# A change to a kernel

A Trainium2 kernel in Tile for eight cores. Each change is traced through the code before it is run; then its result is given, and at the end why.

## The inputs

From the reference program:

~~~python
D_MODEL = 1024
BATCH = 1
SEQ = 512
DEPTH = 2
HEAD_DIM = 64
FOX_HEADS = 8
NSA_HEADS = 8
NSA_KV_GROUPS = 2
NSA_GROUP_SIZE = NSA_HEADS // NSA_KV_GROUPS
CMP_BLOCK = 32
CMP_STRIDE = 16
SLC_BLOCK = 64
N_SELECT = 16
WINDOW = 512
Q_BLOCK = 128
POOL_WINDOWS = (2, 4, 8, 16)
POOL_GROUP = D_MODEL // len(POOL_WINDOWS)
FFN_HIDDEN = -(-8 * D_MODEL // (3 * 256)) * 256
RMS_EPS = 1e-6
NEG_INF = -1e30
BIG = 1e30
N_EVEN = (DEPTH + 1) // 2
N_ODD = DEPTH // 2
MIX_WIDTH = (FOX_HEADS + NSA_HEADS) * HEAD_DIM
KV_DIM = NSA_KV_GROUPS * HEAD_DIM
IN_SIZES = (FOX_HEADS * HEAD_DIM, FOX_HEADS * HEAD_DIM, FOX_HEADS * HEAD_DIM, FOX_HEADS,
            NSA_HEADS * HEAD_DIM, KV_DIM, KV_DIM, KV_DIM, KV_DIM, KV_DIM, KV_DIM, 3 * NSA_HEADS)
IN_COLS = sum(IN_SIZES)
kernel_name = "fox_nsa_pool_hybrid_trunk"
_drawn_inputs = setup_float32
def setup_float32(seed: int = 0) -> dict:
    key = jax.random.key(0)
    ks = jax.random.split(key, 13)
    f32 = jnp.float32
    dh = HEAD_DIM
    x = jax.random.normal(ks[0], (BATCH, SEQ, D_MODEL), f32)
    norm_g = 1.0 + 0.05 * jax.random.normal(ks[1], (DEPTH, 4, D_MODEL), f32)
    attn_w_in = jax.random.normal(ks[2], (N_EVEN, D_MODEL, IN_COLS), f32) * D_MODEL ** -0.5
    fox_b_f = jax.random.uniform(ks[3], (N_EVEN, FOX_HEADS), f32, 1.0, 4.0)
    nsa_cmp_pe = 0.1 * jax.random.normal(ks[4], (N_EVEN, 2, CMP_BLOCK, dh), f32)
    nsa_cmp_w1 = jax.random.normal(ks[5], (N_EVEN, 2, CMP_BLOCK * dh, dh), f32) * (CMP_BLOCK * dh) ** -0.5
    nsa_cmp_w2 = jax.random.normal(ks[6], (N_EVEN, 2, dh, dh), f32) * dh ** -0.5
    attn_w_out = jax.random.normal(ks[7], (N_EVEN, MIX_WIDTH, D_MODEL), f32) * MIX_WIDTH ** -0.5
    pool_w = jax.random.normal(ks[8], (N_ODD, len(POOL_WINDOWS), POOL_GROUP, POOL_GROUP), f32) * POOL_GROUP ** -0.5
    pool_scale = 1.0 + 0.1 * jax.random.normal(ks[9], (N_ODD, D_MODEL), f32)
    ffn_w_gate = jax.random.normal(ks[10], (DEPTH, D_MODEL, FFN_HIDDEN), f32) * D_MODEL ** -0.5
    ffn_w_up = jax.random.normal(ks[11], (DEPTH, D_MODEL, FFN_HIDDEN), f32) * D_MODEL ** -0.5
    ffn_w_down = jax.random.normal(ks[12], (DEPTH, FFN_HIDDEN, D_MODEL), f32) * FFN_HIDDEN ** -0.5
    return {"x": x, "norm_g": norm_g, "attn_w_in": attn_w_in, "fox_b_f": fox_b_f,
            "nsa_cmp_pe": nsa_cmp_pe, "nsa_cmp_w1": nsa_cmp_w1, "nsa_cmp_w2": nsa_cmp_w2,
            "attn_w_out": attn_w_out, "pool_w": pool_w, "pool_scale": pool_scale,
            "ffn_w_gate": ffn_w_gate, "ffn_w_up": ffn_w_up, "ffn_w_down": ffn_w_down}
def setup_float32(seed=0):
    import zlib
    import numpy as np
    out = dict(_drawn_inputs(seed))
    spreads = {}
    factors = {}
    for name, (base, spread) in spreads.items():
        noise = np.random.default_rng([zlib.crc32(name.encode()), seed]).standard_normal(out[name].shape)
        drawn = base * np.exp(spread * noise) if base else spread * noise
        out[name] = __import__('jax').numpy.asarray(drawn.astype(out[name].dtype))
    for name, factor in factors.items():
        out[name] = (out[name] * factor).astype(out[name].dtype)
    return out
def setup_inputs():
    return {k: jnp.asarray(v).astype(jnp.bfloat16) for k, v in setup_float32(0).items()}
~~~

## The kernel

This version passes the check below.

~~~python
import contextlib
import numpy as np
import ml_dtypes
from concourse import bass, mybir
from concourse.libnrt import (PhysicalAddress, get_dma_mask_from_physical, logical_to_physical_core_id)
BF = mybir.dt.bfloat16
F32 = mybir.dt.float32
A = mybir.AluOpType
ACT = mybir.ActivationFunctionType
AX = mybir.AxisListType
D = 1024
EPS = 1e-6
NEG = -1e30
def input_shard_spec():
    return {
        "ffn_w_gate": (None, None, "hbm"),
        "ffn_w_up": (None, None, "hbm"),
        "ffn_w_down": (None, "hbm", None),
    }
def _consts():
    bf = ml_dtypes.bfloat16
    p = np.arange(128)
    ident = (p[:, None] == p[None, :]).astype(np.float32)
    mask_s = np.where(p[None, :] <= p[:, None], 0.0, NEG).astype(np.float32)
    mask_t = mask_s.T.copy()
    tri = (p[:, None] <= p[None, :]).astype(np.float32)
    ones = np.ones((128, 384), np.float32)
    t = np.arange(512)
    cm_t = np.where((t[None, :] >= 16 * p[:, None] + 31) & (p[:, None] < 31), 0.0, NEG).astype(np.float32)
    n = np.arange(32)
    cm_s = np.where((t[:, None] >= 16 * n[None, :] + 31) & (n[None, :] < 31), 0.0, NEG).astype(np.float32)
    cm_s = cm_s.reshape(4, 128, 32).transpose(1, 0, 2).reshape(128, 128)
    c1 = np.concatenate([ident, mask_s, mask_t], axis=1).astype(bf)
    c2 = np.concatenate([tri, ones, cm_t, cm_s], axis=1).astype(bf)
    qx = np.zeros((64, 512), np.float32)
    qx[0] = 1.0
    qx[32] = 1.0
    kx = np.zeros((8, 64, 512 + 512 + 512 + 128), np.float32)
    for r in range(8):
        s = 2.0 ** (-(r + 1.0))
        kx[r, :, 0:512] = qx
        b = (s * t).astype(np.float32)
        hi = b.astype(bf).astype(np.float32)
        for o in (512, 1024):
            kx[r, 0, o:o + 512] = hi
            kx[r, 32, o:o + 512] = b - hi
        b = (s * (16 * n[:31] + 31)).astype(np.float32)
        hi = b.astype(bf).astype(np.float32)
        kx[r, 0, 1536:1567] = hi
        kx[r, 32, 1536:1567] = b - hi
    band = np.zeros((8, 128, 4, 128), np.float32)
    halo = np.zeros((8, 16, 4, 128), np.float32)
    for r in range(8):
        g = r // 2
        for wi, w in enumerate((2, 4, 8, 16)):
            for i in range(128):
                cnt = min(g * 128 + i + 1, w)
                for d in range(w):
                    j = i - d
                    if j >= 0:
                        band[r, j, wi, i] += 1.0 / cnt
                    elif g > 0:
                        halo[r, 16 + j, wi, i] += 1.0 / cnt
                band[r, i, wi, i] -= 1.0
    return (c1, c2, qx.astype(bf), kx.astype(bf), band.astype(bf).reshape(8, 128, 512),
            halo.astype(bf).reshape(8, 16, 512))
def _route(arm, rank_from, rank_to, limit):
    base = arm.logical - arm.logical % 8
    src = logical_to_physical_core_id(base + rank_from, arm.node_id_4, trn_type="TRN2")
    dst = logical_to_physical_core_id(base + rank_to, arm.node_id_4, trn_type="TRN2")
    full = get_dma_mask_from_physical(src, dst)
    mask, cnt = 0, 0
    for e in range(16):
        if full >> e & 1 and cnt < limit:
            mask |= 1 << e
            cnt += 1
    assert cnt == limit, (cnt, limit, hex(full))
    pa = PhysicalAddress.from_phys(dst)
    return pa.pnc, pa.rid, mask
def kernel(tc, ins, outs):
    nc = tc.nc
    V, S, G, T = nc.vector, nc.scalar, nc.gpsimd, nc.tensor
    x, win = ins["x"][0], ins["attn_w_in"][0]
    ng = ins["norm_g"]
    out = outs[0][0]
    c1, c2, qx, kx, band, halo = _consts()
    d_c1 = nc.inline_tensor(c1, name="c_1")
    d_c2 = nc.inline_tensor(c2, name="c_2")
    d_qx = nc.inline_tensor(qx, name="c_qx")
    d_kx = nc.inline_tensor(kx, name="c_kx")
    d_band = nc.inline_tensor(band, name="c_band")
    d_halo = nc.inline_tensor(halo, name="c_halo")
    groups = [list(range(8))]
    with contextlib.ExitStack() as es:
        P = es.enter_context(tc.sbuf_pool(name="sb", bufs=1))
        W = es.enter_context(tc.sbuf_pool(name="wk", bufs=2))
        H = es.enter_context(tc.sbuf_pool(name="hp", bufs=2))
        p1es = contextlib.ExitStack()
        P1 = p1es.enter_context(tc.sbuf_pool(name="p1", bufs=1))
        W1 = p1es.enter_context(tc.sbuf_pool(name="w1p", bufs=2))
        PS = es.enter_context(tc.psum_pool(name="ps", bufs=8))
        def ps(dt=F32, w=512):
            return PS.tile([128, w], dt, name="ps", tag="ps")
        last, hold = [], []
        def dma(**kw):
            with (after(last[0]) if last else contextlib.nullcontext()):
                last[:] = [nc.sync.dma_start(**kw)]
            if hold:
                tc.add_manual_dep(last[0].ins, hold.pop().ins.name,
                                  mybir.DependencyInfo(mybir.DependencyClass.Sync, mybir.DependencyReason.DATA),
                                  reason="bulk loads stay behind an exchange")
        def gate(inst):
            hold[:] = [inst]
        def after(inst):
            return tc.issue_after(inst.ins)
        xs = P1.tile([128, 4, D], BF, name="xs")
        wi = P1.tile([128, 8, 356], BF, name="wi")
        winr = win.rearrange("(k p) c -> p k c", p=128)
        def ldw(c0, src, n):
            dma(out=wi[:, :, c0:c0 + n], in_=winr[:, :, bass.ds(src, n)])
        cb = P.tile([128, 384], BF, name="cb")
        gr = P1.tile([64, 128], BF, name="gr")
        dma(out=cb[:], in_=d_c1[:, :])
        for t in range(4):
            dma(out=xs[:, t, :], in_=x[t * 128:(t + 1) * 128, :])
            if t == 0:
                dma(out=gr[:], in_=ng.rearrange("l i (k p) -> (l i k) p", p=128))
        pid = nc.sync.partition_id()
        grp4 = nc.s_assert_within(pid >> 2, 0, 1)
        grp2 = nc.s_assert_within(pid >> 1, 0, 3)
        top2 = nc.s_assert_within((pid + 2) >> 3, 0, 1)
        h64 = pid * 64
        ldw(192, nc.s_assert_within(h64 + top2 * 128 + 2056, 2056, 2632), 64)
        ldw(128, h64 + 512, 64)
        ldw(256, h64 + 1024, 64)
        ldw(320, nc.s_assert_within(pid * 32 + grp4 * 128 + 2440, 2440, 2792), 32)
        ldw(352, pid + 1536, 1)
        ldw(353, pid * 3 + 2824, 3)
        ldw(64, h64 + 1544, 64)
        ldw(0, h64, 64)
        kn = P1.tile([128, 1664], BF, name="kn")
        bfx = P1.tile([128, 1], BF, name="bfx")
        dma(out=bfx[:], in_=ins["fox_b_f"][0:1, bass.ds(pid, 1)].partition_broadcast(128).rearrange("p a b -> p (a b)"))
        dma(out=kn[0:64, :], in_=d_kx[bass.ds(pid, 1), :, :].rearrange("o p c -> p (o c)"))
        w1 = P1.tile([128, 32, 128], BF, name="w1", tag="w1")
        w2 = P1.tile([128, 192], BF, name="w2")
        G.memset(w2[:], 0.0)
        G.memset(w1[:], 0.0)
        pe = P1.tile([32, 2, 64], BF, name="pe")
        dma(out=pe[:], in_=ins["nsa_cmp_pe"][0].rearrange("k s d -> s k d"))
        q_f = P1.tile([128, 512], BF, name="q_f")
        dma(out=q_f[64:128, :], in_=d_qx[:, :])
        c2t = P1.tile([128, 1152], BF, name="c2t")
        ident = cb[:, 0:128]
        mask_s = cb[:, 128:256]
        mask_t = cb[:, 256:384]
        triones = c2t[:, 0:512]
        cm_t = c2t[:, 512:1024]
        cm_s = c2t[:, 1024:1152]
        q_n, k_s, k_w, k_c = kn[:, 0:512], kn[:, 512:1024], kn[:, 1024:1536], kn[:, 1536:1664]
        xo = P.tile([128, D], BF, name="xo")
        wo = P.tile([128, 8, D], BF, name="wo")
        gb = P.tile([128, 5, D], BF, name="gb")
        def ldg(k, src):
            dma(out=gb[:, k, :], in_=src.partition_broadcast(128))
        wg = [P.tile([128, 8, 1408], BF, name="wg0", tag="wga"), None]
        wu = [P.tile([128, 8, 1408], BF, name="wu0"), None]
        wd = [P.tile([128, 11, D], BF, name="wd0"), None]
        wp = P.tile([128, 8, 256], BF, name="wp")
        bd = P.tile([128, 4, 128], BF, name="bd")
        hb = P.tile([16, 4, 128], BF, name="hb")
        cgs = [(0, 512), (512, 512), (1024, 384)]
        FFNW = {"g": (wg, "ffn_w_gate"), "u": (wu, "ffn_w_up")}
        def ldgu(l, cg, which="gu"):
            c0, n = cgs[cg]
            for wn in which:
                w, src = FFNW[wn]
                for k in (0, 4):
                    dma(out=w[l][:, k:k + 4, c0:c0 + n],
                        in_=ins[src][l, k * 128:(k + 4) * 128, c0:c0 + n].rearrange("(k p) c -> p k c", p=128))
        def ldd(l):
            for k in range(0, 11, 2):
                n = min(2, 11 - k)
                dma(out=wd[l][:, k:k + n, :], in_=ins["ffn_w_down"][l, k * 128:(k + n) * 128, :].rearrange("(k p) c -> p k c", p=128))
        wz = P.tile([128, 512], BF, name="wz")
        V.memset(wz[:], 0.0)
        mhalf = P.tile([128, 4], F32, name="mhalf")
        G.memset(mhalf[:], -0.5)
        va = P1.tile([128, 4, 3, 65], BF, name="va")
        G.memset(va[:], 1.0)
        vc_aug = P1.tile([128, 65], BF, name="vc_aug")
        V.memset(vc_aug[:], 1.0)
        fin = P.tile([128, 3, D], BF, name="fin")
        gg = P1.tile([128, 3, 4], F32, name="gg")
        V.memset(fin[:], 0.0)
        hg = P1.tile([128, 128], BF, name="hg")
        G.memset(hg[:], 0.0)
        eA = P.tile([128, 8, 512], BF, name="eA")
        eB = P.tile([128, 8, 128], BF, name="eB")
        a2r = P.tile([128, 8, 128], BF, name="a2r")
        rcv = [P.tile([128, D], BF, name=f"rcv{l}") for l in range(2)]
        hal = P.tile([16, D], BF, name="hal")
        cc = es.enter_context(tc.collective(replica_groups=groups, shared_outs=[eA[64:128, :, :], eB[:], a2r[:], rcv[0][:], rcv[1][:], hal[:], fin[:]], sems=12))
        def warm(n, dep=None):
            pw = ps()
            for _ in range(n):
                T.matmul(pw[:], lhsT=wz[:, 0:128] if dep is None else dep, rhs=wz[:], start=True, stop=True)
        warm(6)
        ss = P1.tile([128, 4], F32, name="ss")
        rs = P1.tile([128, 4], F32, name="rs")
        gT = P.tile([128, 64], F32, name="gT")
        uT = P1.tile([128, 8, 512], BF, name="uT")
        pg_ = ps(BF, 1024)
        T.transpose(pg_[:, 0:64], gr[:], ident[0:64, 0:64])
        V.tensor_copy(gT[:], pg_[:, 0:64])
        idf = P1.tile([128, 128], F32, name="idf")
        V.tensor_copy(idf[:], ident)
        sq = []
        for t in range(4):
            jk = P1.tile([128, D], BF, name="jk", tag="jk")
            with (after(sq[-1]) if sq else contextlib.nullcontext()):
                sq.append(S.activation(out=jk[:], in_=xs[:, t, :], func=ACT.Square, scale=1.0 / 32.0, accum_out=ss[:, t:t + 1]))
        for t in range(4):
            pt = ps(BF, 1024)
            nk = 5 if t == 3 else 8
            for k in range(nk):
                T.transpose(pt[:, k * 128:(k + 1) * 128], xs[:, t, k * 128:(k + 1) * 128], ident)
            if t == 3:
                pt2 = ps(BF, 1024)
                for k in range(nk, 8):
                    T.transpose(pt2[:, k * 128:(k + 1) * 128], xs[:, t, k * 128:(k + 1) * 128], ident)
            warm((1, 1, 2, 3)[t])
            V.tensor_tensor(uT[:, 0:nk, t * 128:(t + 1) * 128], pt[:, 0:nk * 128].rearrange("p (a b) -> p a b", a=nk),
                            gT[:, 0:nk].unsqueeze(2).to_broadcast([128, nk, 128]), A.mult)
            with after(sq[3]):
                for k in range(nk, 8):
                    S.activation(out=uT[:, k, t * 128:(t + 1) * 128], in_=pt2[:, k * 128:(k + 1) * 128], func=ACT.Copy, scale=gT[:, k:k + 1])
        prev = None
        for (c0, c1_) in ((0, 2), (2, 3), (3, 4)):
            with (after(prev) if prev else contextlib.nullcontext()):
                prev = G.tensor_scalar(ss[:, c0:c1_], ss[:, c0:c1_], EPS, None, A.add)
            with after(prev):
                prev = G.tensor_tensor(rs[:, c0:c1_], ss[:, c0:c1_], mhalf[:, c0:c1_], A.pow)
        k_f = P1.tile([128, 512], BF, name="k_f")
        c_t = P1.tile([128, 544], BF, name="c_t")
        ptp = ps(BF)
        T.transpose(ptp[:, 0:32], pe[:].rearrange("p a b -> p (a b)"), ident[0:32, 0:32])
        V.tensor_copy(out=c_t[:, 512:544], in_=ptp[:, 0:32])
        rsb = P1.tile([128, 512], F32, name="rsb")
        def proj(c0):
            pp = ps()
            for k in range(8):
                T.matmul(pp[:], lhsT=wi[:, k, c0:c0 + 128], rhs=uT[:, k, :], start=k == 0, stop=k == 7)
            return pp
        prs, pk = ps(), ps()
        for k in range(8):
            T.matmul(pk[:], lhsT=wi[:, k, 128:256], rhs=uT[:, k, :], start=k == 0, stop=k == 7)
            if k == 3:
                for t in range(4):
                    T.matmul(prs[:, t * 128:(t + 1) * 128], lhsT=rs[:, t:t + 1].to_broadcast([128, 128]), rhs=idf[:], start=True, stop=True)
        S.copy(out=rsb[:], in_=prs[:])
        aS = P1.tile([128, 512], BF, name="aS")
        bS = P1.tile([128, 4, 32], BF, name="bS")
        i_aS = V.tensor_tensor(aS[64:128, :], pk[64:128, :], rsb[64:128, :], A.mult)
        inc = cc.remote_dma_broadcast_einops(eA[64:128, :, :], aS[64:128, :], remote_sem=cc.sems[10], repeat="R p f -> S p R f")
        gate(i_aS)
        for kv in range(2):
            dma(out=w1[kv * 64:(kv + 1) * 64, :, kv * 64:(kv + 1) * 64],
                in_=ins["nsa_cmp_w1"][0, kv].rearrange("(s d) o -> d s o", d=64))
        dma(out=c2t[:], in_=d_c2[:, :])
        dma(out=w2[0:64, 64:128], in_=ins["nsa_cmp_w2"][0, 0])
        dma(out=w2[64:128, 128:192], in_=ins["nsa_cmp_w2"][0, 1])
        pq = proj(0)
        V.scalar_tensor_tensor(q_n[64:128, :], pq[64:128, :], 0.125, rsb[64:128, :], A.mult, A.mult)
        qe = V.scalar_tensor_tensor(q_f[0:64, :], pq[0:64, :], 0.125, rsb[0:64, :], A.mult, A.mult)
        zz = P1.tile([128, 4, 4], F32, name="zz")
        pv = ps()
        pv3 = pv[:, 0:400].rearrange("p (t c) -> p t c", t=4)
        for t in range(4):
            for k in range(8):
                T.matmul(pv[:, t * 100:t * 100 + 100], lhsT=uT[:, k, t * 128:(t + 1) * 128], rhs=wi[:, k, 256:356], start=k == 0, stop=k == 7)
        i_bS = V.tensor_tensor(bS[:], pv3[:, :, 64:96], rs[:].unsqueeze(2).to_broadcast([128, 4, 32]), A.mult)
        inc2 = cc.remote_dma_broadcast_einops(eB[:], bS[:].rearrange("p a b -> p (a b)"), remote_sem=cc.sems[11], repeat="R p f -> S p R f")
        V.tensor_tensor(zz[:], pv3[:, :, 96:100], rs[:].unsqueeze(2).to_broadcast([128, 4, 4]), A.mult)
        V.tensor_tensor(k_f[0:64, :], pk[0:64, :], rsb[0:64, :], A.mult)
        V.tensor_tensor(va[:, :, 0, 0:64], pv3[:, :, 0:64], rs[:].unsqueeze(2).to_broadcast([128, 4, 64]), A.mult)
        z0 = P1.tile([128, 4], F32, name="z0")
        V.tensor_scalar(z0[:], zz[:, :, 0], bfx[:, 0:1], None, A.add)
        az = P1.tile([128, 4], F32, name="az")
        V.scalar_tensor_tensor(az[:], z0[:], -1.0, z0[:], A.mult, A.max)
        V.tensor_scalar(gg[:].rearrange("p b t -> p t b"), zz[:, :, 1:4], -1.0, 80.0, A.mult, A.min)
        S.activation(out=az[:], in_=az[:], func=ACT.Exp, scale=-1.0)
        S.activation(out=gg[:], in_=gg[:], func=ACT.Exp)
        S.activation(out=az[:], in_=az[:], func=ACT.Ln, bias=1.0)
        wexp = P1.tile([128, 1], F32, name="wexp")
        S.activation(out=wexp[:], in_=az[:, 0:1], func=ACT.Exp)
        V.tensor_scalar(gg[:], gg[:], 1.0, None, A.add)
        gv = nc.s_assert_within(nc.vector.partition_id() >> 2, 0, 1)
        gp = nc.s_assert_within(nc.gpsimd.partition_id() >> 2, 0, 1)
        cc.wait_inc(cc.sems[10], inc, acquire=[eA[64:128, :, :]])
        def slot(k):
            return eA[64:128, bass.ds(gv + k, 1), :].rearrange("p o f -> p (o f)")
        V.tensor_copy(k_s[64:128, :], slot(4))
        i_kw = V.tensor_copy(k_w[64:128, :], slot(6))
        gate(i_kw)
        for hf in range(2):
            dma(out=wo[hf * 64:(hf + 1) * 64, :, :],
                in_=ins["attn_w_out"][0, hf * 512:(hf + 1) * 512, :].rearrange("(r d) c -> d r c", d=64))
        dma(out=xo[:], in_=x[bass.ds(grp2 * 128, 128), :])
        ldg(0, ng[0, 1])
        ldgu(0, 0)
        dma(out=bd[:].rearrange("p a b -> p (a b)"), in_=d_band[bass.ds(pid, 1), :, :].rearrange("o p c -> p (o c)"))
        dma(out=hb[:].rearrange("p a b -> p (a b)"), in_=d_halo[bass.ds(pid, 1), :, :].rearrange("o p c -> p (o c)"))
        lf = P1.tile([128, 4], F32, name="lf")
        with after(i_kw):
            V.scalar_tensor_tensor(lf[:], z0[:], 0.0, az[:], A.min, A.subtract)
        lh = P1.tile([128, 2, 4], BF, name="lh")
        V.tensor_scalar(lh[:, 0, :], lf[:], -1.0, None, A.mult)
        V.scalar_tensor_tensor(lh[:, 1, :], lf[:], -1.0, lh[:, 0, :], A.mult, A.subtract)
        cc.wait_inc(cc.sems[11], inc2, acquire=[eB[:]])
        V.tensor_copy(c_t[0:64, 0:512], slot(0))
        V.tensor_copy(c_t[64:128, 0:512], slot(2))
        for vi in range(2):
            G.tensor_copy(va[:, :, 1 + vi, 0:64].rearrange("p t (s c) -> p s t c", s=2),
                          eB[:, bass.ds(gp * 2 + 4 * vi, 2), :].rearrange("p s (t c) -> p s t c", t=4))
        mx = P1.tile([128, 4, 4], F32, name="mx")
        nm = P1.tile([128, 4, 4], BF, name="nm")
        pTa = P1.tile([128, 4096], BF, name="pTa", tag="w1")
        pT = [[pTa[:, a * 1280 + o:a * 1280 + o + n] for (o, n) in ((0, 512), (512, 384), (896, 256), (1152, 128))] for a in range(3)]
        def s_pass(a, q, k):
            for qt in range(4):
                n = (qt + 1) * 128
                pp = ps()
                T.matmul(pp[:, 0:n], lhsT=q[:, qt * 128:n], rhs=k[:, 0:n], start=True, stop=False)
                T.matmul(pp[:, qt * 128:n], lhsT=ident, rhs=mask_s, start=False, stop=True)
                V.tensor_reduce(out=mx[:, a, qt:qt + 1], in_=pp[:, 0:n], axis=AX.X, op=A.max)
            V.tensor_scalar(nm[:, a, :], mx[:, a, :], -1.0, None, A.mult)
        def t_pass(a, q, k):
            for kt in range(4):
                n = 512 - kt * 128
                pp = ps()
                T.matmul(pp[:, 0:n], lhsT=k[:, kt * 128:(kt + 1) * 128], rhs=q[:, kt * 128:512], start=True, stop=False)
                T.matmul(pp[:, 0:128], lhsT=ident, rhs=mask_t, start=False, stop=False)
                for qt in range(kt, 4):
                    T.matmul(pp[:, (qt - kt) * 128:(qt - kt + 1) * 128], lhsT=nm[:, a, qt:qt + 1].to_broadcast([128, 128]),
                             rhs=ident, start=False, stop=qt == 3)
                S.activation(out=pT[a][kt], in_=pp[:, 0:n], func=ACT.Exp)
        s_pass(1, q_n, k_s)
        s_pass(2, q_n, k_w)
        pkv = ps()
        for s in range(32):
            T.matmul(pkv[:, 0:33], lhsT=w1[:, s, :], rhs=c_t[:, s:s + 513:16], start=s == 0, stop=s == 31)
        hb1 = P1.tile([128, 1], F32, name="hb1")
        hcv = P1.tile([128, 31], F32, name="hcv")
        c2_ = P1.tile([128, 31], F32, name="c2_")
        V.tensor_copy(hb1[:], pkv[:, 32:33])
        V.tensor_scalar(hcv[:], pkv[:, 0:31], hb1[:, 0:1], None, A.add)
        G.tensor_tensor(c2_[:], hcv[:], hcv[:], A.mult)
        G.tensor_scalar(c2_[:], c2_[:], 0.044715, 1.0, A.mult, A.add)
        G.tensor_tensor(c2_[:], c2_[:], hcv[:], A.mult)
        G.tensor_scalar(c2_[:], c2_[:], -1.5957691216057308, 80.0, A.mult, A.min)
        S.activation(out=c2_[:], in_=c2_[:], func=ACT.Exp)
        G.tensor_scalar(c2_[:], c2_[:], 1.0, None, A.add)
        V.reciprocal(c2_[:], c2_[:])
        G.tensor_tensor(hg[:, 0:31], c2_[:], hcv[:], A.mult)
        t_pass(1, q_n, k_s)
        pc = ps()
        for h in range(2):
            for t in range(4):
                T.matmul(pc[:, t * 128:512], lhsT=lh[:, h, t:t + 1].to_broadcast([128, 128]), rhs=triones[:, 0:512 - t * 128],
                         start=h == 0 and t == 0, stop=h == 1 and t == 3)
        S.copy(out=k_f[64:128, :], in_=pc[64:128, :])
        V.tensor_tensor(k_f[96:128, :], pc[96:128, :], k_f[96:128, :], A.subtract)
        t_pass(2, q_n, k_w)
        s_pass(0, q_f, k_f)
        pkc = ps()
        T.matmul(pkc[:, 0:128], lhsT=w2[:, 0:128], rhs=hg[:], start=True, stop=True)
        T.matmul(pkc[:, 128:192], lhsT=hg[:], rhs=w2[:, 128:192], start=True, stop=True)
        S.copy(out=k_c[64:128, :], in_=pkc[64:128, 0:128])
        S.copy(out=vc_aug[:, 0:64], in_=pkc[:, 128:192])
        pp = ps()
        for qt in range(4):
            T.matmul(pp[:, qt * 32:qt * 32 + 32], lhsT=q_n[:, qt * 128:(qt + 1) * 128], rhs=k_c[:, 0:32], start=True, stop=False)
            T.matmul(pp[:, qt * 32:qt * 32 + 32], lhsT=ident, rhs=cm_s[:, qt * 32:qt * 32 + 32], start=False, stop=True)
        V.tensor_reduce(out=mx[:, 3, :], in_=pp[:, 0:128].rearrange("p (a b) -> p a b", a=4), axis=AX.X, op=A.max)
        V.tensor_scalar(nm[:, 3, :], mx[:, 3, :], -1e29, -1.0, A.max, A.mult)
        a2s = P.tile([128, 8, 128], BF, name="a2s", tag="snd")
        ot = P1.tile([128, 4, 128], BF, name="ot")
        oacc = P1.tile([128, 4, 64], F32, name="oacc")
        def branch(a, vcol, gate, last):
            po = ps()
            pv3 = po[:, 0:260].rearrange("p (t c) -> p t c", t=4)
            for qt in range(4):
                if a == 3:
                    T.matmul(po[:, qt * 65:qt * 65 + 65], lhsT=pTc[:, qt * 128:(qt + 1) * 128], rhs=vc_aug[:], start=True, stop=True)
                    continue
                for kt in range(qt + 1):
                    T.matmul(po[:, qt * 65:qt * 65 + 65], lhsT=pT[a][kt][:, (qt - kt) * 128:(qt - kt + 1) * 128], rhs=va[:, kt, vcol, :],
                             start=kt == 0, stop=kt == qt)
            rq = P1.tile([128, 4], F32, name=f"rq{a}")
            if gate is None:
                V.tensor_scalar(rq[:], po[:, 64:260:65], 1e-30, None, A.max)
            else:
                V.scalar_tensor_tensor(rq[:], po[:, 64:260:65], 1e-30, gg[:, gate, :], A.max, A.mult)
            V.reciprocal(rq[:], rq[:])
            rb = rq[:].unsqueeze(2).to_broadcast([128, 4, 64])
            if a == 0:
                V.tensor_tensor(ot[:, :, 0:64], pv3[:, :, 0:64], rb, A.mult)
            elif a == 1:
                V.tensor_tensor(oacc[:], pv3[:, :, 0:64], rb, A.mult)
            else:
                tm = P1.tile([128, 4, 64], F32, name=f"tm{a}")
                V.tensor_tensor(tm[:], pv3[:, :, 0:64], rb, A.mult)
                V.tensor_tensor(ot[:, :, 64:128] if last else oacc[:], oacc[:], tm[:], A.add)
        branch(1, 1, 1, False)
        branch(2, 2, 2, False)
        pp = ps()
        T.matmul(pp[:], lhsT=k_c[:], rhs=q_n[:], start=True, stop=False)
        T.matmul(pp[:], lhsT=ident, rhs=cm_t[:], start=False, stop=False)
        for qt in range(4):
            T.matmul(pp[:, qt * 128:(qt + 1) * 128], lhsT=nm[:, 3, qt:qt + 1].to_broadcast([128, 128]), rhs=ident,
                     start=False, stop=qt == 3)
        pTc = P1.tile([128, 512], BF, name="pTc")
        S.activation(out=pTc[:], in_=pp[:], func=ACT.Exp)
        t_pass(0, q_f, k_f)
        branch(3, None, 0, True)
        branch(0, 0, None, False)
        pt = ps(BF)
        pt2 = ps(BF)
        for qt in range(4):
            T.transpose((pt, pt2)[qt // 2][:, (qt % 2) * 128:(qt % 2 + 1) * 128], ot[:, qt, :], ident)
        a2v = a2s[:].rearrange("p (q d) f -> p q d f", d=2)
        for hf, pp in ((0, pt), (1, pt2)):
            src = pp[:, 0:256].rearrange("p (q f) -> p q f", q=2).unsqueeze(2).to_broadcast([128, 2, 2, 128])
            if hf == 0:
                V.tensor_copy(a2v[:, 0:2, :, :], src)
            else:
                S.copy(out=a2v[:, 2:4, :, :], in_=src)
        inc = cc.remote_dma_broadcast_einops(a2r[:], a2s[:], remote_sem=cc.sems[0], rearrange="R p S f -> S p R f")
        cc.wait_inc(cc.sems[0], inc, acquire=[a2r[:]])
        wsil = P.tile([128, 1], F32, name="wsil")
        S.activation(out=wsil[:], in_=a2s[:, 7, 0:1], func=ACT.Silu)
        warm(7)
        p1es.close()
        P2 = es.enter_context(tc.sbuf_pool(name="p2", bufs=1, reuse_waits="tile"))
        wg[1] = P2.tile([128, 8, 1408], BF, name="wg1")
        wu[1] = P2.tile([128, 8, 1408], BF, name="wu1")
        PIECES = [(0, 512), (512, 256), (768, 256)]
        def pieces():
            return [ps() for _ in PIECES]
        def sumsq(src, n, sq):
            jk = W.tile([128, 512], BF, name="jk2")
            S.activation(out=jk[:, 0:n], in_=src, func=ACT.Square, scale=1.0 / 32.0, accum_out=sq)
        def post_norm(pm, gk, res, ce, name, hook=None, first=None):
            sm = W.tile([128, 3, 3], F32, name="sm")
            mg = W.tile([128, D], F32, name="mg", bufs=1)
            e1 = W.tile([128, 2], F32, name="e1")
            r1 = W.tile([128, 1], F32, name="r1")
            for i, (c0, n) in enumerate(PIECES):
                def make():
                    V.tensor_tensor(mg[:, c0:c0 + n], pm[i][:, 0:n], gb[:, gk, c0:c0 + n], A.mult)
                if i < 2:
                    with (after(first) if first is not None and i == 0 else contextlib.nullcontext()):
                        make()
                sumsq(pm[i][:, 0:n], n, sm[:, 0, i:i + 1])
                if i == 2:
                    make()
                jf = W.tile([128, 512], BF, name="jf")
                V.tensor_tensor_reduce(out=jf[:, 0:n], in0=mg[:, c0:c0 + n], in1=res[:, c0:c0 + n], scale=2.0 / D, scalar=0.0,
                                       op0=A.mult, op1=A.add, accum_out=sm[:, 2, i:i + 1])
                sumsq(mg[:, c0:c0 + n], n, sm[:, 1, i:i + 1])
                if i == 1:
                    G.tensor_scalar(e1[:, 0:1], sm[:, 0, 0:1], sm[:, 0, 1:2], EPS, A.add, A.add)
                if i == 2:
                    G.tensor_scalar(e1[:, 1:2], sm[:, 0, 2:3], e1[:, 0:1], None, A.add)
            G.tensor_tensor(r1[:], e1[:, 1:2], mhalf[:, 0:1], A.pow)
            ab = W.tile([128, 2], F32, name="ab")
            tq = W.tile([128, 1], F32, name="tq")
            c2 = W.tile([128, 1], F32, name="c2")
            r2 = W.tile([128, 1], F32, name="r2")
            pre = V.tensor_reduce(out=ab[:], in_=sm[:, 1:3, :], axis=AX.X, op=A.add)
            with after(pre):
                pre = V.scalar_tensor_tensor(tq[:], ab[:, 0:1], r1[:, 0:1], ab[:, 1:2], A.mult, A.add)
            with after(pre):
                pre = V.scalar_tensor_tensor(c2[:], tq[:], r1[:, 0:1], ce[:], A.mult, A.add)
            with after(pre):
                pre = V.tensor_scalar(c2[:], c2[:], EPS, None, A.max)
            G.tensor_tensor(r2[:], c2[:], mhalf[:, 0:1], A.pow)
            h = H.tile([128, D], BF, name=name, tag="h")
            for (c0, n) in PIECES:
                with after(pre):
                    pre = V.scalar_tensor_tensor(h[:, c0:c0 + n], mg[:, c0:c0 + n], r1[:, 0:1], res[:, c0:c0 + n], A.mult, A.add)
                if hook is not None and c0 == 512:
                    with after(pre):
                        pre = hook(r2)
            return h, r2, c2
        def row_scale(name):
            dg = P.tile([128, 128], BF, name=name, tag="dg")
            return dg, lambda r2: V.tensor_scalar(dg[:], ident, r2[:, 0:1], None, A.mult)
        def transposed(h, dg, gi, name):
            uu = P.tile([128, 8, 128], BF, name=name, tag="uu")
            for c in range(4):
                pt = ps()
                for k in range(2):
                    T.matmul(pt[:, k * 128:(k + 1) * 128], lhsT=h[:, (c * 2 + k) * 128:(c * 2 + k + 1) * 128], rhs=dg[:], start=True, stop=True)
                if c % 2 == 0:
                    V.tensor_tensor(uu[:, c * 2:c * 2 + 2, :], pt[:, 0:256].rearrange("p (a b) -> p a b", a=2),
                                    gT[:, gi * 8 + c * 2:gi * 8 + c * 2 + 2].unsqueeze(2).to_broadcast([128, 2, 128]), A.mult)
                else:
                    for k in range(2):
                        S.activation(out=uu[:, c * 2 + k, :], in_=pt[:, k * 128:(k + 1) * 128], func=ACT.Copy,
                                     scale=gT[:, gi * 8 + c * 2 + k:gi * 8 + c * 2 + k + 1])
            return uu
        def send(dst, src, sem, to, engines=16):
            for arm in tc.SwitchCoreId([mybir.EngineType.Pool], n=128):
                r = arm.logical % 8
                pnc, rid, mask = _route(arm, r, to(r), engines)
                cc.remote_dma(dst, src, remote_sem=sem, pid=pnc, routing_id=rid, dma_engine_mask=mask)
        def ffn(l, uu, sems, name):
            hT = P.tile([128, 11, 128], BF, name=name, tag="hT")
            for c0 in range(0, 11, 4):
                n = min(4, 11 - c0)
                pg, pu = ps(), ps()
                for (pp_, ww) in ((pg, wg[l]), (pu, wu[l])):
                    for i in range(n):
                        for k in range(8):
                            T.matmul(pp_[:, i * 128:(i + 1) * 128], lhsT=ww[:, k, (c0 + i) * 128:(c0 + i + 1) * 128],
                                     rhs=uu[:, k, :], start=k == 0, stop=k == 7)
                sg = W.tile([128, 512], BF, name="sg")
                S.activation(out=sg[:, 0:n * 128], in_=pg[:, 0:n * 128], func=ACT.Silu)
                V.tensor_tensor(hT[:, c0:c0 + n, :].rearrange("p a b -> p (a b)"), pu[:, 0:n * 128], sg[:, 0:n * 128], A.mult)
            snd = P.tile([128, D], BF, name=name + "s", tag="snd")
            pd = pieces()
            def fold(c):
                c0, n = PIECES[c]
                cc.wait_inc(sems[c], 16, acquire=[rcv[l][:, c0:c0 + n]])
                return T.matmul(pd[c][:, 0:n], lhsT=ident, rhs=rcv[l][:, c0:c0 + n], start=False, stop=True, skip_group_check=True)
            for c, (c0, n) in enumerate(PIECES):
                for i in range(11):
                    T.matmul(pd[c][:, 0:n], lhsT=hT[:, i, :], rhs=wd[l][:, i, c0:c0 + n], start=i == 0, stop=i == 10)
                    if c == 2 and i == 5:
                        fold(0)
                pre = (V.tensor_copy if c == 2 else S.copy)(snd[:, c0:c0 + n], pd[c][:, 0:n])
                send(rcv[l][:, c0:c0 + n], snd[:, c0:c0 + n], sems[c], lambda r: r ^ 1)
            fold(1)
            return pd, pre, fold(2)
        ce0 = W.tile([128, 2], F32, name="ce0")
        sumsq(xo[:, 0:512], 512, ce0[:, 0:1])
        sumsq(xo[:, 512:1024], 512, ce0[:, 1:2])
        V.tensor_scalar(ce0[:, 0:1], ce0[:, 0:1], ce0[:, 1:2], EPS, A.add, A.add)
        pm = pieces()
        for c, (c0, n) in enumerate(PIECES):
            for r in range(8):
                op = T.matmul(pm[c][:, 0:n], lhsT=a2r[:, r, :], rhs=wo[:, r, c0:c0 + n], start=r == 0, stop=r == 7)
                if c == 0 and r == 0:
                    gate(op)
        ldg(4, ins["pool_scale"][0])
        dma(out=wp[:], in_=ins["pool_w"][0].rearrange("g (k p) d -> p (g k) d", p=128))
        ldgu(0, 1)
        ldgu(0, 2)
        ldd(0)
        ldg(1, ng[0, 3])
        ldgu(1, 0, "g")
        dg, mk = row_scale("dg1")
        h1, r2, ce = post_norm(pm, 0, xo, ce0[:, 0:1], "h1", mk)
        uu = transposed(h1, dg, 2, "uu1")
        for k in range(8):
            G.tensor_tensor(wp[:, k, :], wp[:, k, :], gb[:, 4, (k // 2) * 256:(k // 2 + 1) * 256], A.mult)
        pd, pre, op = ffn(0, uu, cc.sems[1:4], "hT0")
        gate(op)
        ldgu(1, 0, "u")
        h2, r2, ce = post_norm(pd, 1, h1, ce, "h2", first=pre)
        uh = P.tile([128, D], BF, name="uh", tag="u")
        with tc.high_priority(offset=100):
            uhi = V.tensor_scalar(uh[96:128, :], h2[96:128, :], r2[96:128, 0:1], None, A.mult)
        send(hal[:], uh[112:128, :], cc.sems[4], lambda r: (r + 2) % 8, 4)
        with after(uhi):
            V.tensor_scalar(bd[:], bd[:], r2[:, 0:1], None, A.mult)
        cc.wait_inc(cc.sems[4], 4, acquire=[hal[:]])
        wd[1] = P.tile([128, 11, D], BF, name="wd1", tag="wga")
        plT = P.tile([128, 8, 128], BF, name="plT", tag="uu")
        ppl = [ps(), ps()]
        for c in range(2):
            for i in range(4):
                k = c * 4 + i
                T.matmul(ppl[c][:, i * 128:(i + 1) * 128], lhsT=h2[:, k * 128:(k + 1) * 128], rhs=bd[:, k // 2, :], start=i == 0, stop=False)
        for c in range(2):
            for i in range(4):
                k = c * 4 + i
                op = T.matmul(ppl[c][:, i * 128:(i + 1) * 128], lhsT=hal[:, k * 128:(k + 1) * 128], rhs=hb[:, k // 2, :], start=False, stop=i == 3)
                if k == 0:
                    gate(op)
            if c == 0:
                V.tensor_tensor(plT[:, 0:4, :], ppl[0][:].rearrange("p (a b) -> p a b", a=4),
                                gT[:, 32:36].unsqueeze(2).to_broadcast([128, 4, 128]), A.mult)
            else:
                for k in range(4):
                    S.activation(out=plT[:, 4 + k, :], in_=ppl[1][:, k * 128:(k + 1) * 128], func=ACT.Copy, scale=gT[:, 36 + k:37 + k])
        ldg(2, ng[1, 1])
        ldgu(1, 1)
        ldgu(1, 2)
        ldd(1)
        ldg(3, ng[1, 3])
        py = pieces()
        for g in range(4):
            o = py[(0, 0, 1, 2)[g]][:, 256:512] if g == 1 else py[(0, 0, 1, 2)[g]][:, 0:256]
            for kk in range(2):
                T.matmul(o, lhsT=plT[:, 2 * g + kk, :], rhs=wp[:, 2 * g + kk, :],
                         start=kk == 0, stop=kk == 1)
        dg, mk = row_scale("dg3")
        h3, r2, ce = post_norm(py, 2, h2, ce, "h3", mk)
        uu = transposed(h3, dg, 6, "uu3")
        pd, pre, op = ffn(1, uu, cc.sems[5:8], "hT1")
        sm = W.tile([128, 3, 3], F32, name="sm")
        mg = W.tile([128, D], F32, name="mg", bufs=1)
        e1 = W.tile([128, 2], F32, name="e1")
        for i, (c0, n) in enumerate(PIECES):
            sumsq(pd[i][:, 0:n], n, sm[:, 0, i:i + 1])
            V.tensor_tensor(mg[:, c0:c0 + n], pd[i][:, 0:n], gb[:, 3, c0:c0 + n], A.mult)
            if i == 1:
                V.tensor_scalar(e1[:, 0:1], sm[:, 0, 0:1], sm[:, 0, 1:2], EPS, A.add, A.add)
            if i == 2:
                V.tensor_scalar(e1[:, 1:2], sm[:, 0, 2:3], e1[:, 0:1], None, A.add)
        r1 = W.tile([128, 1], F32, name="r1")
        G.tensor_tensor(r1[:], e1[:, 1:2], mhalf[:, 0:1], A.pow)
        h4 = P.tile([128, 2, 512], BF, name="h4", tag="u")
        od = nc.s_assert_within(nc.vector.partition_id() & 1, 0, 1) * 512
        for c in range(2):
            off = od if c == 0 else 512 - od
            V.scalar_tensor_tensor(h4[:, c, :], mg[:, bass.ds(off, 512)], r1[:, 0:1], h3[:, bass.ds(off, 512)], A.mult, A.add)
        for arm in tc.SwitchCoreId([mybir.EngineType.Pool], n=128):
            r = arm.logical % 8
            if r >= 2:
                pnc, rid, mask = _route(arm, r, 0, 8)
                c = (r % 2) * 512
                cc.remote_dma(fin[:, r // 2 - 1, c:c + 512], h4[:, 0, :], remote_sem=cc.sems[8 + r % 2], pid=pnc, routing_id=rid, dma_engine_mask=mask)
            if r == 0:
                cc.wait_inc(cc.sems[8], 24, acquire=[fin[:, :, 0:512]])
                cc.wait_inc(cc.sems[9], 24, acquire=[fin[:, :, 512:1024]])
        with tc.If(pid == 0):
            for c in range(2):
                nc.sync.dma_start(out=out[0:128, c * 512:(c + 1) * 512], in_=h4[:, c, :])
            for c in range(2):
                nc.sync.dma_start(out=out[128:512, c * 512:(c + 1) * 512].rearrange("(g p) c -> p g c", p=128), in_=fin[:, :, c * 512:(c + 1) * 512])
~~~

## The check

Each version is built for the chip and then run in the instruction-level simulator with its race detector on. The run must end, and the outputs must be finite and agree with the reference within bounds. A version can fail by a data race, a semaphore race, a deadlock, NaN or inf, wrong values, a read of memory that it has not written, or a refusal by the build. The simulator fills memory that was never written with NaN and refuses most reads of bytes that still belong to an earlier tile. Tile gives a tile its slot at its first write; tiles of one tag take their slots in the order in which the code first writes them, while other ready work may be reordered; a deadlock over slots is found when the kernel is built.

## Change 1, to the kernel above

~~~diff
--- before.py
+++ after.py
@@ -120,11 +120,14 @@
             dma(out=wi[:, :, c0:c0 + n], in_=winr[:, :, bass.ds(src, n)])
         cb = P.tile([128, 384], BF, name="cb")
         gr = P1.tile([64, 128], BF, name="gr")
+        pe = P1.tile([32, 2, 64], BF, name="pe")
         dma(out=cb[:], in_=d_c1[:, :])
         for t in range(4):
             dma(out=xs[:, t, :], in_=x[t * 128:(t + 1) * 128, :])
             if t == 0:
                 dma(out=gr[:], in_=ng.rearrange("l i (k p) -> (l i k) p", p=128))
+            if t == 3:
+                dma(out=pe[:], in_=ins["nsa_cmp_pe"][0].rearrange("k s d -> s k d"))
         pid = nc.sync.partition_id()
         grp4 = nc.s_assert_within(pid >> 2, 0, 1)
         grp2 = nc.s_assert_within(pid >> 1, 0, 3)
@@ -146,8 +149,6 @@
         w2 = P1.tile([128, 192], BF, name="w2")
         G.memset(w2[:], 0.0)
         G.memset(w1[:], 0.0)
-        pe = P1.tile([32, 2, 64], BF, name="pe")
-        dma(out=pe[:], in_=ins["nsa_cmp_pe"][0].rearrange("k s d -> s k d"))
         q_f = P1.tile([128, 512], BF, name="q_f")
         dma(out=q_f[64:128, :], in_=d_qx[:, :])
         c2t = P1.tile([128, 1152], BF, name="c2t")
@@ -264,10 +265,10 @@
         i_aS = V.tensor_tensor(aS[64:128, :], pk[64:128, :], rsb[64:128, :], A.mult)
         inc = cc.remote_dma_broadcast_einops(eA[64:128, :, :], aS[64:128, :], remote_sem=cc.sems[10], repeat="R p f -> S p R f")
         gate(i_aS)
+        dma(out=c2t[:], in_=d_c2[:, :])
         for kv in range(2):
             dma(out=w1[kv * 64:(kv + 1) * 64, :, kv * 64:(kv + 1) * 64],
                 in_=ins["nsa_cmp_w1"][0, kv].rearrange("(s d) o -> d s o", d=64))
-        dma(out=c2t[:], in_=d_c2[:, :])
         dma(out=w2[0:64, 64:128], in_=ins["nsa_cmp_w2"][0, 0])
         dma(out=w2[64:128, 128:192], in_=ins["nsa_cmp_w2"][0, 1])
         pq = proj(0)
@@ -308,9 +309,7 @@
                 in_=ins["attn_w_out"][0, hf * 512:(hf + 1) * 512, :].rearrange("(r d) c -> d r c", d=64))
         dma(out=xo[:], in_=x[bass.ds(grp2 * 128, 128), :])
         ldg(0, ng[0, 1])
-        ldgu(0, 0)
-        dma(out=bd[:].rearrange("p a b -> p (a b)"), in_=d_band[bass.ds(pid, 1), :, :].rearrange("o p c -> p (o c)"))
-        dma(out=hb[:].rearrange("p a b -> p (a b)"), in_=d_halo[bass.ds(pid, 1), :, :].rearrange("o p c -> p (o c)"))
+        ldgu(0, 0, "g")
         lf = P1.tile([128, 4], F32, name="lf")
         with after(i_kw):
             V.scalar_tensor_tensor(lf[:], z0[:], 0.0, az[:], A.min, A.subtract)
@@ -318,8 +317,8 @@
         V.tensor_scalar(lh[:, 0, :], lf[:], -1.0, None, A.mult)
         V.scalar_tensor_tensor(lh[:, 1, :], lf[:], -1.0, lh[:, 0, :], A.mult, A.subtract)
         cc.wait_inc(cc.sems[11], inc2, acquire=[eB[:]])
-        V.tensor_copy(c_t[0:64, 0:512], slot(0))
-        V.tensor_copy(c_t[64:128, 0:512], slot(2))
+        for hf in range(2):
+            G.tensor_copy(c_t[hf * 64:(hf + 1) * 64, 0:512], eA[64:128, bass.ds(gp + 2 * hf, 1), :].rearrange("p o f -> p (o f)"))
         for vi in range(2):
             G.tensor_copy(va[:, :, 1 + vi, 0:64].rearrange("p t (s c) -> p s t c", s=2),
                           eB[:, bass.ds(gp * 2 + 4 * vi, 2), :].rearrange("p s (t c) -> p s t c", t=4))
@@ -347,6 +346,13 @@
                 S.activation(out=pT[a][kt], in_=pp[:, 0:n], func=ACT.Exp)
         s_pass(1, q_n, k_s)
         s_pass(2, q_n, k_w)
+        pc = ps()
+        for h in range(2):
+            for t in range(4):
+                T.matmul(pc[:, t * 128:512], lhsT=lh[:, h, t:t + 1].to_broadcast([128, 128]), rhs=triones[:, 0:512 - t * 128],
+                         start=h == 0 and t == 0, stop=h == 1 and t == 3)
+        S.copy(out=k_f[64:128, :], in_=pc[64:128, :])
+        V.tensor_tensor(k_f[96:128, :], pc[96:128, :], k_f[96:128, :], A.subtract)
         pkv = ps()
         for s in range(32):
             T.matmul(pkv[:, 0:33], lhsT=w1[:, s, :], rhs=c_t[:, s:s + 513:16], start=s == 0, stop=s == 31)
@@ -364,15 +370,8 @@
         V.reciprocal(c2_[:], c2_[:])
         G.tensor_tensor(hg[:, 0:31], c2_[:], hcv[:], A.mult)
         t_pass(1, q_n, k_s)
-        pc = ps()
-        for h in range(2):
-            for t in range(4):
-                T.matmul(pc[:, t * 128:512], lhsT=lh[:, h, t:t + 1].to_broadcast([128, 128]), rhs=triones[:, 0:512 - t * 128],
-                         start=h == 0 and t == 0, stop=h == 1 and t == 3)
-        S.copy(out=k_f[64:128, :], in_=pc[64:128, :])
-        V.tensor_tensor(k_f[96:128, :], pc[96:128, :], k_f[96:128, :], A.subtract)
+        s_pass(0, q_f, k_f)
         t_pass(2, q_n, k_w)
-        s_pass(0, q_f, k_f)
         pkc = ps()
         T.matmul(pkc[:, 0:128], lhsT=w2[:, 0:128], rhs=hg[:], start=True, stop=True)
         T.matmul(pkc[:, 128:192], lhsT=hg[:], rhs=w2[:, 128:192], start=True, stop=True)
@@ -450,42 +449,51 @@
             return [ps() for _ in PIECES]
         def sumsq(src, n, sq):
             jk = W.tile([128, 512], BF, name="jk2")
-            S.activation(out=jk[:, 0:n], in_=src, func=ACT.Square, scale=1.0 / 32.0, accum_out=sq)
+            return S.activation(out=jk[:, 0:n], in_=src, func=ACT.Square, scale=1.0 / 32.0, accum_out=sq)
+        i_r2 = []
         def post_norm(pm, gk, res, ce, name, hook=None, first=None):
             sm = W.tile([128, 3, 3], F32, name="sm")
             mg = W.tile([128, D], F32, name="mg", bufs=1)
             e1 = W.tile([128, 2], F32, name="e1")
             r1 = W.tile([128, 1], F32, name="r1")
-            for i, (c0, n) in enumerate(PIECES):
-                def make():
-                    V.tensor_tensor(mg[:, c0:c0 + n], pm[i][:, 0:n], gb[:, gk, c0:c0 + n], A.mult)
-                if i < 2:
-                    with (after(first) if first is not None and i == 0 else contextlib.nullcontext()):
-                        make()
-                sumsq(pm[i][:, 0:n], n, sm[:, 0, i:i + 1])
-                if i == 2:
-                    make()
+            def nul():
+                return contextlib.nullcontext()
+            def seq(prev, f):
+                with (after(prev) if prev is not None else nul()):
+                    return f()
+            def mul(i):
+                c0, n = PIECES[i]
+                return V.tensor_tensor(mg[:, c0:c0 + n], pm[i][:, 0:n], gb[:, gk, c0:c0 + n], A.mult)
+            def dot(i, k):
+                c0, n = PIECES[i]
                 jf = W.tile([128, 512], BF, name="jf")
-                V.tensor_tensor_reduce(out=jf[:, 0:n], in0=mg[:, c0:c0 + n], in1=res[:, c0:c0 + n], scale=2.0 / D, scalar=0.0,
-                                       op0=A.mult, op1=A.add, accum_out=sm[:, 2, i:i + 1])
-                sumsq(mg[:, c0:c0 + n], n, sm[:, 1, i:i + 1])
-                if i == 1:
-                    G.tensor_scalar(e1[:, 0:1], sm[:, 0, 0:1], sm[:, 0, 1:2], EPS, A.add, A.add)
-                if i == 2:
-                    G.tensor_scalar(e1[:, 1:2], sm[:, 0, 2:3], e1[:, 0:1], None, A.add)
+                return V.tensor_tensor_reduce(out=jf[:, 0:n], in0=mg[:, c0:c0 + n], in1=(mg if k == 1 else res)[:, c0:c0 + n],
+                                              scale=(1.0 if k == 1 else 2.0) / D, scalar=0.0,
+                                              op0=A.mult, op1=A.add, accum_out=sm[:, k, i:i + 1])
+            def sqr(i, k):
+                c0, n = PIECES[i]
+                return sumsq(pm[i][:, 0:n] if k == 0 else mg[:, c0:c0 + n], n, sm[:, k, i:i + 1])
+            a = None
+            for (i, k) in ((0, 0), (1, 0), (2, 0), (1, 1), (2, 1)):
+                a = seq(a, lambda: sqr(i, k))
+            v = first
+            for f in (lambda: mul(0), lambda: mul(1), lambda: dot(0, 2), lambda: mul(2), lambda: dot(0, 1), lambda: dot(1, 2), lambda: dot(2, 2)):
+                v = seq(v, f)
+            G.tensor_scalar(e1[:, 0:1], sm[:, 0, 0:1], sm[:, 0, 1:2], EPS, A.add, A.add)
+            G.tensor_scalar(e1[:, 1:2], sm[:, 0, 2:3], e1[:, 0:1], None, A.add)
             G.tensor_tensor(r1[:], e1[:, 1:2], mhalf[:, 0:1], A.pow)
             ab = W.tile([128, 2], F32, name="ab")
             tq = W.tile([128, 1], F32, name="tq")
             c2 = W.tile([128, 1], F32, name="c2")
             r2 = W.tile([128, 1], F32, name="r2")
-            pre = V.tensor_reduce(out=ab[:], in_=sm[:, 1:3, :], axis=AX.X, op=A.add)
+            pre = seq(v, lambda: V.tensor_reduce(out=ab[:], in_=sm[:, 1:3, :], axis=AX.X, op=A.add))
             with after(pre):
                 pre = V.scalar_tensor_tensor(tq[:], ab[:, 0:1], r1[:, 0:1], ab[:, 1:2], A.mult, A.add)
             with after(pre):
                 pre = V.scalar_tensor_tensor(c2[:], tq[:], r1[:, 0:1], ce[:], A.mult, A.add)
             with after(pre):
                 pre = V.tensor_scalar(c2[:], c2[:], EPS, None, A.max)
-            G.tensor_tensor(r2[:], c2[:], mhalf[:, 0:1], A.pow)
+            i_r2[:] = [G.tensor_tensor(r2[:], c2[:], mhalf[:, 0:1], A.pow)]
             h = H.tile([128, D], BF, name=name, tag="h")
             for (c0, n) in PIECES:
                 with after(pre):
@@ -556,16 +564,20 @@
                     gate(op)
         ldg(4, ins["pool_scale"][0])
         dma(out=wp[:], in_=ins["pool_w"][0].rearrange("g (k p) d -> p (g k) d", p=128))
+        ldgu(0, 0, "u")
         ldgu(0, 1)
         ldgu(0, 2)
         ldd(0)
+        dma(out=bd[:].rearrange("p a b -> p (a b)"), in_=d_band[bass.ds(pid, 1), :, :].rearrange("o p c -> p (o c)"))
+        dma(out=hb[:].rearrange("p a b -> p (a b)"), in_=d_halo[bass.ds(pid, 1), :, :].rearrange("o p c -> p (o c)"))
         ldg(1, ng[0, 3])
         ldgu(1, 0, "g")
         dg, mk = row_scale("dg1")
         h1, r2, ce = post_norm(pm, 0, xo, ce0[:, 0:1], "h1", mk)
         uu = transposed(h1, dg, 2, "uu1")
         for k in range(8):
-            G.tensor_tensor(wp[:, k, :], wp[:, k, :], gb[:, 4, (k // 2) * 256:(k // 2 + 1) * 256], A.mult)
+            with after(i_r2[0]):
+                G.tensor_tensor(wp[:, k, :], wp[:, k, :], gb[:, 4, (k // 2) * 256:(k // 2 + 1) * 256], A.mult)
         pd, pre, op = ffn(0, uu, cc.sems[1:4], "hT0")
         gate(op)
         ldgu(1, 0, "u")
@@ -590,12 +602,14 @@
                 op = T.matmul(ppl[c][:, i * 128:(i + 1) * 128], lhsT=hal[:, k * 128:(k + 1) * 128], rhs=hb[:, k // 2, :], start=False, stop=i == 3)
                 if k == 0:
                     gate(op)
-            if c == 0:
-                V.tensor_tensor(plT[:, 0:4, :], ppl[0][:].rearrange("p (a b) -> p a b", a=4),
-                                gT[:, 32:36].unsqueeze(2).to_broadcast([128, 4, 128]), A.mult)
-            else:
-                for k in range(4):
-                    S.activation(out=plT[:, 4 + k, :], in_=ppl[1][:, k * 128:(k + 1) * 128], func=ACT.Copy, scale=gT[:, 36 + k:37 + k])
+            for o in (0, 2):
+                k = c * 4 + o
+                if o == 0:
+                    V.tensor_tensor(plT[:, k:k + 2, :], ppl[c][:, 0:256].rearrange("p (a b) -> p a b", a=2),
+                                    gT[:, 32 + k:34 + k].unsqueeze(2).to_broadcast([128, 2, 128]), A.mult)
+                else:
+                    for kk in (k, k + 1):
+                        S.activation(out=plT[:, kk, :], in_=ppl[c][:, (kk % 4) * 128:(kk % 4 + 1) * 128], func=ACT.Copy, scale=gT[:, 32 + kk:33 + kk])
         ldg(2, ng[1, 1])
         ldgu(1, 1)
         ldgu(1, 2)
~~~

### Trace

1. The diff, in order.
 - The `pe` tile moves up, and its DMA moves to just after the `t == 3` load of `xs`.
 - The `c2t` DMA moves ahead of the two `w1` DMAs and becomes the one held by `gate(i_aS)`.
 - `ldgu(0, 0)` becomes `ldgu(0, 0, "g")`; its "u" half, `bd` and `hb` move behind the attention output projection.
 - The copies of `eA` slots into `c_t` move from the vector engine to GpSimd, indexed by `gp`.
 - The `pc` block (one tile of tag `ps`, `k_f[64:128]`) moves ahead of `pkv`; `s_pass(0, ...)` moves ahead of `t_pass(2, ...)`.
 - `sumsq` returns its instruction; `i_r2` is new.
 - `post_norm` is rewritten: a loop of `sqr` calls, then a loop of `mul`/`dot` calls, on `sm`, `mg`, `jf`, `jk2` and `pm`.
 - The `wp` scaling is put behind `i_r2[0]`.
 - The `plT` evacuation is split into halves per bank.

2. `pe`: is it written before `T.transpose(ptp[:, 0:32], pe...)`? The DMA `dma(out=pe[:], ...)` still stands well ahead of that line in the code, into the same [32, 2, 64] tile. It closes.

3. `c2t`: readers are `triones` (in `pc`), `cm_s` and `cm_t`. All come after the DMA. The held dependency on `i_aS` now attaches to the `c2t` load, and each later `dma` is issued after the previous one, so the `w1` loads remain behind it on that queue. `w1` is zeroed by `G.memset(w1[:], 0.0)` earlier under the same tile, so the DMA writes follow the memset. No missing writer.

4. Weight loads: does `wu0` columns 0:512 arrive before `ffn(0, ...)`? `ldgu(0, 0, "u")` precedes that call in the code, as do `bd` and `hb`, first read by `V.tensor_scalar(bd[:], bd[:], r2...)` and by the `hal` matmuls. The loads wait on `op`, the first projection matmul, through `gate(op)`; that matmul needs `a2r` and `wo`, and `wo` is loaded earlier. No cycle.

5. GpSimd copies: for hf = 0 the index is gp + 0, for hf = 1 gp + 2, with gp in 0..1, so slots 0..3, matching the former `slot(0)` and `slot(2)`. `eA` and `c_t` are both in SBUF, so the ban on GpSimd in PSUM, stated by the Trainium skill under "PSUM — Partial Sum Buffer", is not touched. The hf = 0 copy reads partitions 64 to 127 and writes 0 to 63. Does any page forbid different start partitions on this engine? The Trainium skill does not say; this leaves a small doubt about legality, not a finding. The data was acquired by `cc.wait_inc(cc.sems[10], inc, acquire=[eA[64:128, :, :]])`.

6. `pc` earlier: `lh` is computed above, `triones` comes from `c2t`, `k_f[0:64]` is written with `pk`. The bank goes free after the `S.copy` and the subtraction. `s_pass(0, q_f, k_f)` follows those writes in code, and writes `mx[:, 0]` and `nm[:, 0]`; `nm[:, 0]` is read by `t_pass(0, ...)` later. `pTa` shares the one slot of tag `w1`, and its first write in `t_pass(1, ...)` still follows the `pkv` matmuls. Closed.

7. `post_norm`, which terms of `sm` are filled? Row 0: `sqr(0,0)`, `sqr(1,0)`, `sqr(2,0)`. Row 1: `dot(0, 1)`, `sqr(1,1)`, `sqr(2,1)`. Row 2: `dot(0,2)`, `dot(1,2)`, `dot(2,2)`. All nine are present. For row 1, the scale (1/32) squared is 1/1024 and `1.0 / D` is 1/1024, so the arithmetic agrees.

8. Do the lambdas bind late? `a = seq(a, lambda: sqr(i, k))` calls `f()` inside `seq` in the same trip, so (i, k) has the right value. The same immediacy fixes when each instruction is traced. Running the first loop by hand:
 - trip 1, (0,0): reads `pm[0][:, 0:512]`, writes `sm[:, 0, 0]`;
 - trip 2, (1,0): reads `pm[1][:, 0:256]`;
 - trip 3, (2,0): reads `pm[2][:, 0:256]`;
 - trip 4, (1,1): the expression `pm[i][:, 0:n] if k == 0 else mg[:, c0:c0 + n]` takes the second arm and reads `mg[:, 512:768]`;
 - trip 5, (2,1): reads `mg[:, 768:1024]`.

9. Who has written `mg[:, 512:768]` by trip 4? `mg = W.tile([128, D], F32, name="mg", bufs=1)` is a new tile at the top of the call. Its only writers are `mul(0)`, `mul(1)` and `mul(2)`, all called in the second loop, `for f in (lambda: mul(0), lambda: mul(1), ...)`, which starts only after the first loop has ended. So in trace order, both ACT squares of `mg` precede every write of it.

10. Might the dependency tracker reorder them, so that the square waits for `mul(1)`? Dependencies are derived from the order of accesses in the trace: a later write after an earlier read makes the write wait for the read. `mul(1)` would thus wait for `sqr(1,1)`, the wrong direction. No `after(...)` or manual edge ties `sqr(1,1)` to `mul(1)`; `seq` chains ACT to ACT and V to V only. The former code had `make()` ahead of `sumsq(mg[:, c0:c0 + n], ...)` in each trip; that order is gone.

11. What would the read meet? On the first call (`h1`) no `mg` has been written, so the tile has no slot yet and its bytes hold nothing of this tile. On the second call the one `mg` slot belongs to the earlier tile. Either way the read has no valid contents. Could this show up as a slot cycle at build instead, since the slot comes at a write and the read is traced before every write? That depends on how the builder treats a read without a slot, which the printed lines do not settle. The underlying fault is a read before any write.

12. Remaining places. `i_r2[:] = [...]` is filled inside `post_norm` before the `wp` loop reads `i_r2[0]`, both on GpSimd. For `plT`, c = 0 covers k 0,1 on V and 2,3 on ACT; c = 1 covers 4,5 and 6,7. The ACT columns `(kk % 4) * 128` are 256 and 384, and the `gT` columns 32 + kk match the former ones. Both engines read one bank, which Tile serialises.

13. Weighing: the certain fault, on every schedule, is ACT reading `mg` columns 512 to 1023 ahead of every write in the first `post_norm`. A build-time deadlock or refusal is the alternative face of the same fault; the partition-shifted GpSimd copy is a lesser doubt. The forecast is a read of memory never written.

Verdict before the run: it reads memory that it has not written, or goes out of bounds (chance of passing: 4 in 100).

### Result

The version read memory that it had not written, or went out of bounds.

~~~text
concourse.bass_interp.WorkerFailure: Worker process crashed during simulation: 1 (exit code 1), 2 (exit code 1), 3 (exit code 1), 4 (exit code 1), 5 (exit code 1), 6 (exit code 1), 7 (exit code 1), 8 (exit code 1)
Worker 1 raised RuntimeError: Attempt to read data for sbuf tensor mg_774 (id: 83) accessed memory that's uninitialized
(The other workers' errors are in this exception's `raised`, and on stderr.)
~~~

## Trying a fix

Steps 8 to 10 found it: `sqr(1, 1)` and `sqr(2, 1)` are traced before every `mul`. `mg_774`, id 83 in worker 1's message, is `post_norm`'s `mg`. Only these two squares must move behind the `mul` loop; `pm` squares may stay.

~~~diff
--- before.py
+++ after.py
@@ -475,9 +475,11 @@
                 return sumsq(pm[i][:, 0:n] if k == 0 else mg[:, c0:c0 + n], n, sm[:, k, i:i + 1])
             a = None
-            for (i, k) in ((0, 0), (1, 0), (2, 0), (1, 1), (2, 1)):
+            for (i, k) in ((0, 0), (1, 0), (2, 0)):
                 a = seq(a, lambda: sqr(i, k))
             v = first
             for f in (lambda: mul(0), lambda: mul(1), lambda: dot(0, 2), lambda: mul(2), lambda: dot(0, 1), lambda: dot(1, 2), lambda: dot(2, 2)):
                 v = seq(v, f)
+            for (i, k) in ((1, 1), (2, 1)):
+                a = seq(a, lambda: sqr(i, k))
             G.tensor_scalar(e1[:, 0:1], sm[:, 0, 0:1], sm[:, 0, 1:2], EPS, A.add, A.add)
             G.tensor_scalar(e1[:, 1:2], sm[:, 0, 2:3], e1[:, 0:1], None, A.add)
~~~

Both squares now follow all three `mul` calls, so each takes a read-after-write dependency on its columns of `mg`. The chain `a` keeps the intended ACT order, and no vector instruction in the second loop waits for the moved squares, so no cycle arises. All nine `sm` terms still precede `tensor_reduce`. What remains is a second fault that the crash hid, chiefly in the GpSimd copy from partitions 64:128 into 0:64. Chance of passing: 87 in 100.

The patched version passed the check.

The run confirms that the build and the check accept both squares after the multiplies; the patched version was not run on a chip. It cures the fault and gives up no part of the change. "Only these two squares must move behind the `mul` loop" overstates it: `sqr(1, 1)` has to follow only `mul(1)`, and `sqr(2, 1)` only `mul(2)`. The printed code shows no other place with this slip. The second fault that the try still expected behind the crash was not found by the check.

## Why change 1 failed

Tile takes dependencies from the order in which the code makes the accesses, a rule of the language. Before the change, `make()` stood ahead of `sumsq(mg[:, c0:c0 + n], ...)` in each trip, which protected the squares.

A chip would be harmed too (not run): by the code, the entries of `sqr(1, 1)` and `sqr(2, 1)` in `sm` would hold sums of squares of stale bytes, and `ab`, `c2` and `r2` are computed from them.

The trace in hindsight. Steps 8 to 10 decided it. Step 11 left open whether a read before the slot exists would show as a slot cycle or a refusal at build; the message settles that the kernel was built and the simulator refused the read. The GpSimd copies that step 5 doubted, one of them from partitions 64 to 127 into 0 to 63, stand unchanged in the patched version, so the check accepts them, which settles nothing about the chip.

To carry over. When calls are reordered, for instance when a loop of interleaved calls is split into one loop per engine, list for each tile the calls in code order and check that every read still comes after the call that writes those columns; per-engine `after` chains do not restore a lost cross-engine order.
